# Transformer trunk with delta-rule mixer, mixture of experts and attention layers

A Trainium2 kernel in raw Bass, and a series of changes to it. Each change is traced through the code, then its result is given.

Most of the weights are packed into 358 tiles of `stream`, and SP loads these tiles in order into the 12 slots of `ring`. Each load raises that slot's `full` semaphore by 16, and PE raises `free` once for each tile it has finished with. PE runs the matmuls into eight PSUM banks, ACT evaluates table functions and evacuates banks, and DVE does the elementwise work and the reductions, with named semaphores ordering the engines. In the expert section PE fills banks 0 to 3 with gate and up products, ACT and DVE turn them into `hid`, and PE accumulates the down products of all 32 experts in banks 4 to 7. Those four banks are first set by matmuls of a zeroed piece of `arena`, and `hid_ok` counts both that zeroing and each `hid` write.

## The inputs

The reference program's inputs, by name, type and shape:

~~~text
x: float32 [1, 256, 1024]
c: float32 [1, 1024]
ctx: float32 [1, 256, 1024]
c_ctx: float32 [1024]
w_mod: float32 [1, 1024, 6144]
b_mod: float32 [1, 6144]
norm1_g: float32 [1, 1024]
w_in: float32 [1, 1024, 2576]
conv_w: float32 [1, 3, 3, 1536]
a_log: float32 [1, 2, 4]
dt_bias: float32 [1, 2, 4]
onorm_g: float32 [1, 128]
w_out: float32 [1, 1024, 1024]
norm2_g: float32 [1, 1024]
w_group: float32 [1, 1024, 4]
b_group: float32 [1, 4]
w_router: float32 [1, 1024, 32]
b_router: float32 [1, 32]
w_gate: float32 [1, 32, 1024, 512]
w_up: float32 [1, 32, 1024, 512]
w_down: float32 [1, 32, 512, 1024]
final_g: float32 [1024]
mem_2: float32 [1, 256, 1024]
positions_2: int32 [1, 256]
mix_pre_g_2: float32 [2, 1024]
mix_post_g_2: float32 [2, 1024]
w_in_2: float32 [2, 1024, 1952]
mla_cq_g_2: float32 [2, 384]
mla_ckv_g_2: float32 [2, 256]
mla_w_uq_2: float32 [2, 384, 768]
mla_w_ukv_2: float32 [2, 256, 1024]
sgu_norm_g_2: float32 [2, 4, 64]
sgu_w_s_2: float32 [2, 4, 128, 128]
sgu_b_s_2: float32 [2, 4, 128]
diff_lam_q1_2: float32 [2, 32]
diff_lam_k1_2: float32 [2, 32]
diff_lam_q2_2: float32 [2, 32]
diff_lam_k2_2: float32 [2, 32]
diff_sub_g_2: float32 [2, 64]
w_mix_out_2: float32 [2, 1024, 1024]
mem_pre_g_2: float32 [2, 1024]
mem_post_g_2: float32 [2, 1024]
mem_kv_g_2: float32 [2, 1024]
mem_w_q_2: float32 [2, 1024, 1024]
mem_w_kv_2: float32 [2, 1024, 2048]
mem_w_o_2: float32 [2, 1024, 1024]
ffn_pre_g_2: float32 [2, 1024]
ffn_post_g_2: float32 [2, 1024]
ffn_w_up_2: float32 [2, 1024, 5632]
ffn_conv_w_2: float32 [2, 3, 5632]
ffn_conv_b_2: float32 [2, 5632]
ffn_w_down_2: float32 [2, 2816, 1024]
~~~

## The kernel

This version passes the check below. Parts that the changes do not touch are left out, as marked.

~~~python
from contextlib import ExitStack
import concourse.bass as bass
from concourse import mybir
F32 = mybir.dt.float32
I32 = mybir.dt.int32
ALU = mybir.AluOpType
ACT = mybir.ActivationFunctionType
AX = mybir.AxisListType
P = 128
D = 1024
T = 256
TT = T // P
KC = D // P
EPS = 1e-6
H1 = 4
NEXP, NGRP, EPG = 32, 4, 8
DFF = 2816
GRID_R, GRID_W = 4, 64
PW = GRID_W + 2
SLOT = 2048
SLOTS = 12
NEG = -1.0e30
LEVELS = [1, 2, 4, 8, 16, 32, 64]
MLA_H, MLA_D, MLA_R = 8, 96, 32
DIFF_H = 4
XH = 4
N_FREQ = 24
LAYERS = 2
FFN_PAIRS = DFF // 256
S_MOD, S_IN, S_OUT = 24, 10, 4
S_EXP = 6
S_PRE = S_MOD + S_IN + S_OUT
S_MOE = S_EXP * NEXP
S_LAYER = 8 + 2 + 1 + 4 + 4 + 8 + 4 + 3 * FFN_PAIRS
S_ALL = S_PRE + S_MOE + LAYERS * S_LAYER
def offsets(sizes):
    at, out = 0, {}
    for name, n in sizes:
        out[name] = (at, n)
        at += n
    return out, at
PAR_1 = [("norm1", KC), ("norm2", KC), ("final", KC), ("bmod", 6 * KC), ("c", 2 * KC), ("conv", 9 * 12),
         ("onorm", 1), ("wgates", KC * 16), ("wroute", KC * 36)]
PAR_L = [("mix_pre", KC), ("mix_post", KC), ("cq", 3), ("ckv", 2), ("mem_pre", KC), ("mem_post", KC),
         ("mem_kv", KC), ("ffn_pre", KC), ("ffn_post", KC), ("fconv", 3 * 44), ("fbias", 44), ("sgu_b", 4)]
PAR, N_PAR = offsets(PAR_1 + [(f"{n}{l}", k) for l in range(LAYERS) for n, k in PAR_L])
ROW_1 = [("alog", 8), ("dtb", 8), ("bgroup", 4), ("brouter", 32)]
ROW_L = [("sgu_g", 256), ("sub_g", 64), ("lam", 128)]
ROW, N_ROW = offsets(ROW_1 + [(f"{n}{l}", k) for l in range(LAYERS) for n, k in ROW_L])
CST, N_CST = offsets([("ident", P), ("ones", P), ("cum0", P), ("cum1", P), ("neg0", P), ("neg1", P),
                      ("lev0", P * len(LEVELS)), ("lev1", P * len(LEVELS)), ("dftc", 2 * P),
                      ("invf", N_FREQ), ("first4", 4), ("first8", 8)])
def constants():
    import numpy as np
    c = np.zeros((P, N_CST), np.float32)
    def put(name, a):
        o, n = CST[name]
        c[:, o:o + n] = np.asarray(a, np.float64).reshape(P, n)
# ... lines 59 to 77 left out
    put("invf", np.tile(np.concatenate([f1, f2]), (P, 1)))
    put("first4", np.tile(np.arange(4, 0, -1), (P, 1)))
    put("first8", np.tile(np.arange(8, 0, -1), (P, 1)))
    return c, np.ascontiguousarray(dft, np.float32)
def trunk_kernel(nc, stream, par_d, row_d, cst_d, dft_d, xc_d, mem_d, pos_d, sguw_d, out_d):
    ctx = ExitStack()
    with ctx:
        def sb(name, shape, dt=F32):
            return ctx.enter_context(nc.sbuf_tensor(name, shape, dt))
        def sem(name):
            return ctx.enter_context(nc.semaphore(name))
        ring = sb("ring", [P, SLOTS, SLOT])
        cst = sb("cst", [P, N_CST])
        par = sb("par", [P, N_PAR])
# ... lines 92 to 94 left out
        ipos = sb("ipos", [P, TT], I32)
        arena = sb("arena", [P, 19456])
        ps = ctx.enter_context(nc.psum_tensor("ps", [P, 8, 512], F32))
        def view(t, at, *dims):
            n = 1
            for d in dims:
                n *= d
            v = t[:, at:at + n]
            if len(dims) == 2:
                v = v.rearrange("p (a b) -> p a b", a=dims[0])
            elif len(dims) == 3:
                v = v.rearrange("p (a b c) -> p a b c", a=dims[0], b=dims[1])
            return v
        def C(name, *dims):
            o, n = CST[name]
            return view(cst, o, *(dims or (n,)))
        def PR(name, *dims):
            o, n = PAR[name]
            return view(par, o, *(dims or (n,)))
        def RW(name, *dims):
            o, n = ROW[name]
            return view(row, o, *(dims or (n,)))
        ident, ones = C("ident"), C("ones")
        sm_at = [0]
        def S(*dims):
            n = 1
            for d in dims:
                n *= d
            v = view(small, sm_at[0], *dims)
            sm_at[0] += n
            assert sm_at[0] <= 1400
            return v
        def bank(b, *dims):
            n = 1
            for d in dims:
                n *= d
            k = -(-n // 512)
            v = ps[:, b:b + k, :].rearrange("p a b -> p (a b)")[:, 0:n]
            if len(dims) == 2:
                v = v.rearrange("p (a b) -> p a b", a=dims[0])
            elif len(dims) == 3:
                v = v.rearrange("p (a b c) -> p a b c", a=dims[0], b=dims[1])
            return v
        def over(a, shape, axis=1):
            return a.unsqueeze(axis).to_broadcast(shape)
        def wA(s, c, half, kc=KC):
            n = SLOT // kc
            return ring[:, s % SLOTS, c * n + half * P:c * n + half * P + P]
        def wB(s, c, lo, n, kc=KC, width=None):
            w = width or SLOT // kc
            return ring[:, s % SLOTS, c * w + lo:c * w + lo + n]
        silu_c = S(KC, 2)
        mods = S(6 * KC, 2)
# ... lines 148 to 169 left out
        def A(at, *dims):
            return view(arena, at, *dims)
        ctxT = A(0, KC, T)
        gate_w = PR("wgates", KC, 16)
# ... lines 174 to 193 left out
        rs = A(4096, 2 * T)
        wrow = A(4608, NEXP, T)
        diag = A(12800, 4, T)
        hid = A(14848, 4, T)
        sg = A(15872, 2, 2, T)
        h = h2
        memN = A(4608, KC, T)
        cat = A(6656, KC, T)
        yb = A(8704, KC, T)
        cv = A(8704, 5, T)
        krt = A(9984, TT, 32)
        zt = A(10048, TT, 512)
        dt_ = A(11072, TT, 768)
        qt = A(12608, TT, 768)
        kc = A(14144, TT, 768)
        vt = A(15680, TT, 512)
        QT, KT = A(0, MLA_H, T), A(2048, MLA_H, T)
        rtmp = A(16704, 4, TT * 8 * 16)
        rtk = A(17728, 4, TT * 16)
        Pb = [A(16704, TT, T), A(17216, TT, T), A(13120, TT, T), A(13632, TT, T)]
        PTb = [A(17728, TT, T), A(18240, TT, T)]
        ot = A(18752, TT, 256)
        dqT, dkT = A(8704, 2, T), A(9216, 2, T)
        ob = A(12608, TT, 256)
        sguw = A(14144, 4, P)
        xc2 = A(14656, TT, 256)
        memn = A(8704, KC, T)
        vm = A(10752, TT, D)
        qm = A(12800, KC, T)
        km = A(0, KC, T)
        ca = A(8704, 2, 4, T)
        fT = A(10752, 2, 2, T)
        ld_par, ld_x, ld_mem, ld_dft, ld_sgu, out_done = [sem(f"ld{i}") for i in range(6)]
        full = [sem(f"slot_full{i}") for i in range(SLOTS)]
        free = sem("slots_free")
        v_step, a_step, zeroed = sem("v_step"), sem("a_step"), sem("zeroed")
        sq_ok, ss_ps, h_ok, x_ok = sem("sq_ok"), sem("ss_ps"), sem("h_ok"), sem("x_ok")
        root_ok = sem("root_ok")
        silu_c_ok, mod_ps, mods_ok = sem("silu_c_ok"), sem("mod_ps"), sem("mods_ok")
        proj_ps, proj_ev = sem("proj_ps"), sem("proj_ev")
        conv_ok, act_ok = sem("conv_ok"), sem("act_ok")
        l2_sq, l2_ps, l2_ok = sem("l2_sq"), sem("l2_ps"), sem("l2_ok")
        gate_v, gate_a, gate_ps = sem("gate_v"), sem("gate_a"), sem("gate_ps")
        four_ps, four_g, four_cat = sem("four_ps"), sem("four_g"), sem("four_cat")
        gdn = {n: sem("gdn_" + n) for n in ("rows", "gb", "kk", "pre", "exp", "eq", "m", "ct", "u", "uc", "vv", "d",
                                            "tr", "tok", "nw", "nwc", "vn", "vnc", "st", "S")}
        o_sq, o_ps, o_ok = sem("o_sq"), sem("o_ps"), sem("o_ok")
        rt_ps, rt_v, rt_a, rt_w = sem("rt_ps"), sem("rt_v"), sem("rt_a"), sem("rt_w")
        dg_ok, wr_ps, wr_ok = sem("dg_ok"), sem("wr_ps"), sem("wr_ok")
        gu_ps, sg_ok, hid_ok, moe_ps = sem("gu_ps"), sem("sg_ok"), sem("hid_ok"), sem("moe_ps")
        up_w = sem("sg_up")
        rope_v, rope_a = sem("rope_v"), sem("rope_a")
        mem_sq, mem_ok = sem("mem_sq"), sem("mem_ok")
        qk_ok, tq_ps, tq_ev = sem("qk_ok"), sem("tq_ps"), sem("tq_ev")
        sc_ps, max_ok, exp_ok, p_ok, pt_ps, pt_ev, o2_ps, o2_ev = [
            sem("at_" + n) for n in ("sc", "max", "exp", "p", "pt", "ptev", "o", "oev")]
        ln_ok, mix_ps, ob_ok = sem("ln_ok"), sem("mix_ps"), sem("ob_ok")
        ot_ok, tc_ps, cat_ok = sem("ot_ok"), sem("tc_ps"), sem("cat_ok")
        memn_ok = sem("memn_ok")
        up_ps, tap_ok, conv2_ok, gelu_ok, f_ok, ffn_ps, y_ok = [
            sem("ffn_" + n) for n in ("up", "tap", "conv", "gelu", "f", "y", "yev")]
        block = ctx.enter_context(nc.Block())
        @block.sync
        def _(sp):
            for n in range(SLOTS):
                sp.dma_start(ring[:, n, :], stream[n]).then_inc(full[n], 16)
            with sp.Fori(1, S_ALL // SLOTS) as r:
                for j in range(SLOTS):
                    sp.wait_ge(free, r * SLOTS + (j - SLOTS + 1))
                    sp.dma_start(ring[:, j, :], stream[r * SLOTS + j]).then_inc(full[j], 16)
            for n in range(S_ALL // SLOTS * SLOTS, S_ALL):
                sp.wait_ge(free, n - SLOTS + 1)
                sp.dma_start(ring[:, n % SLOTS, :], stream[n]).then_inc(full[n % SLOTS], 16)
        @block.gpsimd
        def _(pool):
            pool.wait_ge(h_ok, 1)
            nc.gpsimd.memset(arena[:, 6144:12960], 0.0).then_inc(zeroed, 1)
        def new_step(eng, step):
            n = [0]
            def link(ins):
                n[0] += 1
                ins.then_inc(step, 1)
                eng.wait_ge(step, n[0])
            return link
        def new_signal(eng):
            counts = {}
            def signal(ins, s, wait=True):
                counts[s.name] = counts.get(s.name, 0) + 1
                ins.then_inc(s, 1)
                if wait:
                    eng.wait_ge(s, counts[s.name])
                return counts[s.name]
            return signal
        @block.tensor
        def _(pe):
            pend = [0]
            pos = [0]
            jobs = [0]
            def mm(out, lhsT, rhs, start=True, stop=True, inc=None, tr=False, skip=False):
                if tr:
                    i = nc.tensor.transpose(out, lhsT, rhs)
                else:
                    i = nc.tensor.matmul(out, lhsT, rhs, start=start, stop=stop, skip_group_check=skip)
                if inc is not None:
                    i.then_inc(inc, 1)
                elif pend[0]:
                    i.then_inc(free, pend[0])
                    pend[0] = 0
                return i
            def arrive():
                n = pos[0]
                pe.wait_ge(full[n % SLOTS], 16 * (n // SLOTS + 1))
                pos[0] += 1
                return n
            def release():
                pend[0] += 1
            def job_bank():
                j = jobs[0]
                if j >= 4:
                    pe.wait_ge(proj_ev, j - 3)
                jobs[0] += 1
                return j % 4
            def job_a(s, half, mov, n, kc=KC):
                out = bank(job_bank(), n)
                for c in range(kc):
                    mm(out, wA(s, c, half, kc), mov[:, c, :], c == 0, c == kc - 1,
                       proj_ps if c == kc - 1 else None)
            def job_b(s, src, t0, lo, n, tiles=1, kc=KC, width=None):
                b = job_bank()
                for t in range(tiles):
                    for c in range(kc):
                        last = c == kc - 1
                        mm(bank(b, tiles * n)[:, t * n:t * n + n], src[:, c, t0 + t * P:t0 + t * P + P],
                           wB(s, c, lo, n, kc, width), c == 0, last, proj_ps if last and t == tiles - 1 else None)
            norms = [0]
            def sum_squares(parts, n):
                norms[0] += 1
                pe.wait_ge(sq_ok, norms[0])
                if norms[0] > 1:
                    pe.wait_ge(h_ok, norms[0] - 1)
                for k, (v, chunks) in enumerate(parts):
                    for i, c in enumerate(chunks):
                        last = i == len(chunks) - 1
                        mm(bank(4, len(parts) * n)[:, k * n:k * n + n], ones, v[:, c, :], i == 0, last,
                           ss_ps if last and k == len(parts) - 1 else None)
            pe.wait_ge(ld_par, 48)
            sum_squares([(sqA, range(KC))], 2 * T)
            pe.wait_ge(silu_c_ok, 1)
            with pe.Fori(0, S_MOD // SLOTS) as r:
                for j in range(SLOTS):
                    pe.wait_ge(full[j], r * 16 + 16)
                    for half in range(2):
                        for c in range(KC):
                            i = nc.tensor.matmul(ps[:, 5, bass.ds(r * (4 * SLOTS) + (4 * j + 2 * half), 2)],
                                                 wA(j, c, half), silu_c[:, c, :], start=c == 0, stop=c == KC - 1)
                    i.then_inc(free, 1)
            pos[0] = S_MOD
            mm(bank(6, 1), ident, ident[:, 0:1], inc=mod_ps)
# ... lines 352 to 391 left out
            for s in range(4):
                tiles = (s, s ^ 1)
                xs = s >= 2
                def heads(b, lhsT, rhs, sig=None):
                    for hd in range(H1):
                        mm(bank(b, H1, P)[:, hd, :], lhsT(hd), rhs(hd), inc=sig if hd == H1 - 1 else None)
                if s == 0:
                    pe.wait_ge(four_cat, 4)
                for d in range(2):
# ... lines 401 to 404 left out
                    mm(bank(2 + d, 512), ones, bU[:, d].rearrange("p h i -> p (h i)"), inc=gdn["gb"])
                    heads(4 + d, lambda hd: kT[:, hd, tk], lambda hd: kT[:, hd, tk], None if xs else gdn["kk"])
                    if xs:
                        heads(6 + d, lambda hd: kT[:, hd, tk], lambda hd: qT[:, hd, tq], gdn["kk"])
                for d in range(2):
                    pe.wait_ge(gdn["ct"], 14 * s + d + 1)
                    for hd in range(H1):
                        mm(bank(d, H1, P)[:, hd, :], bC[:, d, hd, :], ident, tr=True,
                           inc=gdn["u"] if hd == H1 - 1 else None)
                for v in range(1, len(LEVELS)):
                    for d in range(2):
                        pe.wait_ge(gdn["ct"], 14 * s + 2 * v + d + 1)
                        pe.wait_ge(gdn["d"], 14 * s + 2 * (v - 1) + d + 1)
                        heads(d, lambda hd: bC[:, d, hd, :], lambda hd: bD[:, d, hd, :], gdn["u"])
                    for d in range(2):
                        pe.wait_ge(gdn["uc"], 12 * s + 2 * (v - 1) + d + 1)
                        if v < len(LEVELS) - 1:
                            heads(2 + d, lambda hd: bT[:, d, hd, :], lambda hd: bU[:, d, hd, :])
                        heads(4 + d, lambda hd: bU[:, d, hd, :], lambda hd: bT[:, d, hd, :], gdn["vv"])
                for d in range(2):
                    for hd in range(H1):
                        mm(bank(d, H1, P)[:, hd, :], kT[:, hd, tiles[d] * P:tiles[d] * P + P], ident, tr=True)
                    for hd in range(H1):
                        mm(bank(6 + d, H1, P)[:, hd, :], vT[:, hd, tiles[d] * P:tiles[d] * P + P], ident, tr=True,
                           inc=gdn["tr"] if hd == H1 - 1 else None)
                for d in range(2):
                    pe.wait_ge(gdn["d"], 14 * s + 12 + d + 1)
                    pe.wait_ge(gdn["tok"], 2 * s + d + 1)
                    heads(2 + d, lambda hd: bM[:, d, hd, :], lambda hd: bT[:, d, hd, :], gdn["nw"])
                for d in range(2):
                    pe.wait_ge(gdn["nwc"], 2 * s + d + 1)
                    pe.wait_ge(gdn["S"], 2 * s + d + 1)
                    for hd in range(H1):
                        mm(bank(4 + d, H1, P)[:, hd, :], bT[:, d, hd, :], bD[:, d, hd, :], True, False)
                        mm(bank(4 + d, H1, P)[:, hd, :], bU[:, d, hd, :], bS[:, d, hd, :], False, True,
                           inc=gdn["vn"] if hd == H1 - 1 else None)
                for d in range(2):
                    pe.wait_ge(gdn["vnc"], 2 * s + d + 1)
                    if xs:
                        for hd in range(H1):
                            mm(bank(6 + d, H1, P)[:, hd, :], bS[:, d, hd, :], bQ[:, d, hd, :], True, False)
                            mm(bank(6 + d, H1, P)[:, hd, :], bV[:, d, hd, :], bA[:, d, hd, :], False, True)
                    heads(d, lambda hd: bC[:, d, hd, :], lambda hd: bV[:, d, hd, :], gdn["st"])
            pe.wait_ge(o_sq, 1)
            for k in range(2):
                mm(bank(2 + k, 512), ones, sqo[:, 2 * k:2 * k + 2, :].rearrange("p h t -> p (h t)"),
                   inc=o_ps if k else None)
            pe.wait_ge(o_ok, 1)
            for k in range(S_OUT):
                s = arrive()
                for half in range(2):
                    b = job_bank()
                    for c in range(KC):
                        mm(bank(b, T), wA(s, c, half), catF[:, c, :] if c < 4 else oT[:, c - 4, :], c == 0, c == KC - 1,
                           proj_ps if c == KC - 1 else None)
                release()
            sum_squares([(sq, range(KC))], T)
            pe.wait_ge(h_ok, norms[0])
            rw = PR("wroute", KC, 36)
            b = job_bank()
            for t in range(TT):
                for c in range(KC):
                    mm(bank(b, TT, 36)[:, t, :], h2[:, c, t * P:t * P + P], rw[:, c, :], c == 0, c == KC - 1,
                       proj_ps if c == KC - 1 and t == 1 else None)
            for g in range(NEXP // 2):
                pe.wait_ge(dg_ok, g + 1)
                if g >= 2:
                    pe.wait_ge(wr_ok, g - 1)
                mm(bank(g % 2, 512), ones, diag[:, g % 2 * 2:g % 2 * 2 + 2, :].rearrange("p e t -> p (e t)"), inc=wr_ps)
            zero_l, zero_r = arena[:, 12800:12928], arena[:, 12928:13440]
            pe.wait_ge(hid_ok, 1)
            for b in range(4):
                mm(bank(4 + b, 512), zero_l, zero_r, True, False, skip=True)
            p0 = pos[0]
            assert p0 == S_PRE and not pend[0]
            with pe.Fori(0, NEXP // 2) as i:
                for u in range(2):
                    for j in range(2):
                        pe.wait_ge(hid_ok, i * 4 + (2 * u + j))
                        for w in range(2):
                            n = p0 + 6 * u + 2 * j + w
                            pe.wait_ge(full[n % SLOTS], i * 16 + 16 * (n // SLOTS + 1))
                            for half in range(2):
                                for c in range(KC):
                                    last = c == KC - 1
                                    mm(bank(2 * j + w, 2, T)[:, half, :], wA(n, c, half), h2[:, c, :], c == 0, last,
                                       gu_ps if last and half and w else None)
                            if w == 0:
                                release()
                        release()
                    for kk in range(2):
                        pe.wait_ge(hid_ok, i * 4 + (2 * u + kk + 2))
                        for o in range(KC):
                            n = p0 + 6 * u + 4 + o // 4
                            if kk == 0 and o % 4 == 0:
                                pe.wait_ge(full[n % SLOTS], i * 16 + 16 * (n // SLOTS + 1))
                            for k in (2 * kk, 2 * kk + 1):
                                ins = nc.tensor.matmul(
                                    bank(4 + o // 2, 2, T)[:, o % 2, :],
                                    ring[:, n % SLOTS, k * 512 + o % 4 * P:k * 512 + o % 4 * P + P], hid[:, k, :],
                                    start=False, stop=False, skip_group_check=True)
                                if pend[0]:
                                    ins.then_inc(free, pend[0])
                                    pend[0] = 0
                            if kk == 1 and o % 4 == 3:
                                ins.then_inc(free, 1)
            pos[0] = p0 + S_MOE
            mm(bank(0, 1), ident, ident[:, 0:1], inc=moe_ps)
            sum_squares([(sq, range(KC))], T)
            pe.wait_ge(mem_sq, 1)
            for c in range(KC):
                mm(bank(5, T), ones, cat[:, c, :], c == 0, c == KC - 1, inc=moe_ps if c == KC - 1 else None)
            for l in range(LAYERS):
                sum_squares([(sq, range(KC))], T)
                pe.wait_ge(h_ok, norms[0])
                h_ready = [norms[0]]
                for k in range(8):
                    s = arrive()
                    if k < 3:
                        for half in range(2 if k < 2 else 1):
                            job_a(s, half, h, T)
                        if k == 2:
                            job_b(s, h, 0, P, 32, tiles=2)
                    else:
                        job_b(s, h, 0, 0, T, tiles=2)
                    release()
                sum_squares([(sq, range(3)), (sq, range(3, 5))], T)
                pe.wait_ge(h_ok, norms[0])
                for k in range(2):
                    s = arrive()
                    for t in range(TT):
                        job_b(s, cv, t * P, 0, 384, kc=3, width=384)
                    release()
                s = arrive()
                for t in range(TT):
                    for n in range(2):
                        job_b(s, cv[:, 3:5, :], t * P, n * 512, 512, kc=2, width=1024)
                release()
                tq0 = 10 * l
                for k in range(10):
                    if k >= 4:
                        pe.wait_ge(tq_ev, tq0 + k - 3)
                    if k == 0:
                        pe.wait_ge(qk_ok, 3 * l + 1)
                    if k == 4:
                        pe.wait_ge(qk_ok, 3 * l + 2)
                    if k == 8:
                        pe.wait_ge(qk_ok, 3 * l + 3)
                    if k < 8:
                        src = qt if k < 4 else kc
                        for hh in range(2):
                            hd = 2 * (k % 4) + hh
                            for t in range(TT):
                                mm(bank(4 + k % 4, 2, T)[0:MLA_D, hh, t * P:t * P + P],
                                   src[:, t, hd * MLA_D:hd * MLA_D + MLA_D], ident, tr=True,
                                   inc=tq_ps if hh and t else None)
                    else:
                        for c in range(2):
# ... lines 563 to 609 left out
                def attention(units):
                    scores(16 * l + units[0], units[0] % 2, units[0])
                    for u in units:
                        if u + 1 in units:
                            scores(16 * l + u + 1, (u + 1) % 2, u + 1)
                        values(16 * l + u, u % 2, u)
# ... lines 616 to 659 left out
                def up(i):
                    f = FFN_PAIRS * l + i
                    if f >= 2:
                        pe.wait_ge(f_ok, f - 1)
                    for w in range(2):
                        s = arrive()
                        for half in range(2):
                            for c in range(KC):
                                last = c == KC - 1
                                mm(bank(2 * (f % 2) + w, 2, T)[:, half, :], wA(s, c, half), h[:, c, :], c == 0, last,
                                   up_ps if last and half and w else None)
                        release()
                def down(i):
                    f = FFN_PAIRS * l + i
                    s = arrive()
                    pe.wait_ge(f_ok, f + 1)
                    for o in range(KC):
                        for k in range(2):
                            mm(bank(4 + o // 2, 2, T)[:, o % 2, :],
                               ring[:, s % SLOTS, k * 1024 + o * P:k * 1024 + o * P + P], fT[:, f % 2, k, :],
                               i == 0 and k == 0 and o % 2 == 0, False, skip=True,
                               inc=ffn_ps if i == FFN_PAIRS - 1 and k and o == KC - 1 else None)
                    release()
# ... lines 683 to 690 left out
        def _(act):
# ... lines 692 to 697 left out
            A_ = nc.scalar.activation
            signal = new_signal(act)
            jobs, norms = [0], [0]
            def take():
                act.wait_ge(proj_ps, jobs[0] + 1)
                jobs[0] += 1
                return (jobs[0] - 1) % 4
            def evac(dst, src, fn=ACT.Copy, done=True):
                i = A_(dst, src, fn)
                if done:
                    i.then_inc(proj_ev, 1)
            def squares(dst, src, after=None):
                norms[0] += 1
                if after is not None:
                    act.wait_ge(h_ok, after)
                A_(dst, src, ACT.Square).then_inc(sq_ok, 1)
            def root(dst, src, n):
                return A_(dst, src, ACT.Sqrt, scale=1.0 / n, bias=EPS)
            def norm_root(dst=rs[:, 0:T]):
                act.wait_ge(ss_ps, norms[0])
                root(dst, bank(4, T), D).then_inc(root_ok, 1)
# ... lines 719 to 744 left out
            def smooth(j):
                act.wait_ge(conv_ok, j + 1)
                v = qT[:, j, :] if j < 4 else kT[:, j - 4, :] if j < 8 else vT[:, j - 8, :]
                A_(v, v, ACT.Silu).then_inc(act_ok, 1)
# ... lines 749 to 809 left out
            for g in range(NEXP // 2):
                act.wait_ge(wr_ps, g + 1)
                A_(wrow[:, 2 * g:2 * g + 2, :], bank(g % 2, 2, T), ACT.Copy).then_inc(wr_ok, 1)
            with act.Fori(0, NEXP // 2) as i:
                for u in range(2):
                    for j in range(2):
# ... lines 816 to 871 left out
                def exps(u):
                    g, q = g0 + u, u % 2
                    act.wait_ge(max_ok, g + 1)
                    scale = (MLA_D if u < 8 else 32 if u < 12 else 256) ** -0.5
                    n = 4 if 8 <= u < 12 else 2
                    for k in range(n):
                        i = A_(Pb[2 * (k // 2) + q][:, k % 2, :], bank(2 * q + k // 2, TT, T)[:, k % 2, :], ACT.Exp,
                               bias=nmx[:, q, k:k + 1], scale=scale, accum_out=rsum[:, q, k:k + 1])
                    i.then_inc(exp_ok, 1)
# ... lines 881 to 892 left out
                def attention(units):
                    exps(units[0])
                    for u in units:
                        if u + 1 in units:
                            exps(u + 1)
                        outs(u)
# ... lines 899 to 950 left out
        def _(dve):
            V = nc.vector
            link = new_step(dve, v_step)
            signal = new_signal(dve)
            MUL, ADD, SUB, MAX = ALU.mult, ALU.add, ALU.subtract, ALU.max
            def tt(out, a, b, op=MUL):
                return V.tensor_tensor(out, a, b, op)
            def ts(out, a, s1, op0, s2=None, op1=None):
                return V.tensor_scalar(out, a, s1, s2, op0, op1) if op1 is not None else V.tensor_scalar(out, a, s1, None, op0)
            def stt(out, a, s1, b, op0=MUL, op1=ADD):
                return V.scalar_tensor_tensor(out, a, s1, b, op0, op1)
            roots = [0]
            def rstd(v):
                roots[0] += 1
                dve.wait_ge(root_ok, roots[0])
                link(V.reciprocal(v, v))
# ... lines 967 to 1045 left out
            for s in range(4):
# ... lines 1047 to 1049 left out
                def per_head(v, d):
                    return over(v[:, d, tiles[d], :], full_h, 2)
# ... lines 1052 to 1058 left out
                for d in range(2):
                    dve.wait_ge(gdn["kk"], 2 * s + d + 1)
                    dve.wait_ge(gdn["exp"], 2 * s + d + 1)
                    link(tt(bM[:, d], bank(4 + d, H1, P), bC[:, d]))
# ... lines 1063 to 1094 left out
                            link(tt(o, o, bank(6 + d, H1, P), ADD))
                    link(tt(bS[:, d], bS[:, d], per_head(et, d)))
                    signal(tt(bS[:, d], bS[:, d], bank(d, H1, P), ADD), gdn["S"])
            rstd(rso)
            link(tt(oT, oT, rso))
            signal(stt(oT, oT, PR("onorm"), zT, MUL, MUL), o_ok)
            for c in range(KC):
                dve.wait_ge(proj_ev, 21 + c + 1)
                i = stt(xT[:, c, :], yb[:, c, :], mods[:, 2 * KC + c, 0:1], xT[:, c, :])
            signal(i, x_ok)
            def pre_norm(dst, g, b=None, src=xT, n=KC):
                rstd(rs[:, 0:T])
                link(tt(sq, src[:, :, :], over(rs[:, 0:T], [P, KC, T])))
                for c in range(KC):
                    i = ts(dst[:, c, :], sq[:, c, :], g[:, c:c + 1], MUL) if b is None else \
                        ts(dst[:, c, :], sq[:, c, :], g[:, c:c + 1], MUL, b(c), ADD)
                signal(i, h_ok)
            def post_norm(g):
                rstd(rs[:, 0:T])
                link(tt(yb, yb, over(rs[:, 0:T], [P, KC, T])))
                for c in range(KC):
                    i = stt(xT[:, c, :], yb[:, c, :], g[:, c:c + 1], xT[:, c, :])
                signal(i, h_ok)
            pre_norm(h2, mul2, lambda c: mods[:, 3 * KC + c, 0:1])
            dve.wait_ge(proj_ev, 30)
            m, den, m1, m2, w1, w2, dd = r1v[:, 0], r1v[:, 1], r1v[:, 3], r1v[:, 4], r1v[:, 5], r1v[:, 6], r1v[:, 2]
            lg, le = logits[:, :, 0:4], logits[:, :, 4:36]
            link(tt(lg, lg, over(RW("bgroup"), [P, TT, 4]), ADD))
            link(tt(le, le, over(RW("brouter"), [P, TT, 32]), ADD))
            def col(v, n):
                return over(v, [P, TT, n], 2)
            def first_max(onehot, mxv, src, tmp, first, n):
                link(V.tensor_reduce(mxv, src, axis=AX.X, op=MAX))
                link(tt(tmp, src, col(mxv, n), ALU.is_ge))
                link(tt(tmp, tmp, over(C(first), [P, TT, n])))
                link(V.tensor_reduce(den, tmp, axis=AX.X, op=MAX))
                link(tt(onehot, tmp, col(den, n), ALU.is_equal))
            first_max(r4b, m, lg, r4a, "first4", 4)
            link(tt(r4a, lg, col(m, 4), SUB))
            link(tt(elp.rearrange("p t (g e) -> p t g e", g=4), le.rearrange("p t (g e) -> p t g e", g=4),
                    r4b.unsqueeze(3).to_broadcast([P, TT, 4, 8])))
            link(V.tensor_reduce(r8a, elp.rearrange("p t (g e) -> p t e g", g=4), axis=AX.X, op=ADD))
            first_max(r8b, m1, r8a, r8c, "first8", 8)
            link(stt(r8a, r8b, NEG, r8a))
            first_max(r8c, m2, r8a, r8c, "first8", 8)
            signal(tt(dd, m2, m1, SUB), rt_v)
            dve.wait_ge(rt_a, 1)
            link(V.tensor_reduce(den, r4a, axis=AX.X, op=ADD))
            link(ts(w1, dd, 1.0, ADD))
            link(tt(w1, w1, den))
            link(V.reciprocal(w1, w1))
            link(tt(w2, w1, dd))
            link(tt(r8b, r8b, col(w1, 8)))
            link(tt(r8c, r8c, col(w2, 8)))
            link(tt(r8b, r8b, r8c, ADD))
            for t in range(TT):
                link(tt(comb[:, t, :].rearrange("p (g e) -> p g e", g=4), over(r4b[:, t, :], [P, 4, 8], 2),
                        over(r8b[:, t, :], [P, 4, 8])))
            for g in range(NEXP // 2):
                if g >= 2:
                    dve.wait_ge(wr_ps, g - 1)
                for e in range(2):
                    i = tt(diag[:, g % 2 * 2 + e, :].rearrange("p (t j) -> p t j", t=TT), over(ident, [P, TT, P]),
                           over(comb[:, :, 2 * g + e], [P, TT, P], 2))
                i.then_inc(dg_ok, 1)
            dve.wait_ge(wr_ok, NEXP // 2)
            V.memset(arena[:, 12800:13440], 0.0).then_inc(hid_ok, 1)
            with dve.Fori(0, NEXP // 2) as i:
                for u in range(2):
                    for j in range(2):
                        dve.wait_ge(sg_ok, i * 4 + (2 * u + j + 1))
                        tt(sg[:, j], sg[:, j], bank(2 * j + 1, 2, T)).then_inc(up_w, 1)
                        dve.wait_ge(up_w, i * 4 + (2 * u + j + 1))
                        tt(hid[:, 2 * j:2 * j + 2, :], sg[:, j],
                           over(arena[:, bass.ds(i * (2 * T) + (4608 + u * T), T)], [P, 2, T])).then_inc(hid_ok, 1)
            dve.wait_ge(moe_ps, 1)
            for c in range(KC):
                i = stt(xT[:, c, :], bank(4 + c // 2, 2, T)[:, c % 2, :], mods[:, 5 * KC + c, 0:1], xT[:, c, :])
            signal(i, x_ok)
            pre_norm(xT, PR("final"))
            rstd(rs[:, T:2 * T])
            signal(tt(memN, memN, over(rs[:, T:2 * T], [P, KC, T])), mem_ok)
            for l in range(LAYERS):
                n0 = 3 + 7 * l
                g0 = 16 * l
                e0 = 30 + 55 * l
                pre_norm(h, PR(f"mix_pre{l}"))
                rstd(rs)
                for c in range(5):
                    g = PR(f"cq{l}")[:, c:c + 1] if c < 3 else PR(f"ckv{l}")[:, c - 3:c - 2]
                    i = stt(cv[:, c, :], cv[:, c, :], g, rs[:, 0:T] if c < 3 else rs[:, T:2 * T], MUL, MUL)
                signal(i, h_ok)
                dve.wait_ge(proj_ev, e0 + 8)
                vv = zt[:, :, 256:512].rearrange("p t (g c) -> p t g c", g=4)
                s8 = [P, TT, 4, 64]
                st, stb = [x.rearrange("p (t g) -> p t g", t=TT) for x in (st8, st8b)]
                tmp = A(16704, TT, 4, 64)
                link(V.tensor_reduce(st, vv, axis=AX.X, op=ADD))
                link(ts(st8, st8, 1.0 / 64, MUL))
                link(tt(vv, vv, st.unsqueeze(3).to_broadcast(s8), SUB))
                link(tt(tmp, vv, vv))
                signal(V.tensor_reduce(stb, tmp, axis=AX.X, op=ADD), ln_ok)
                rstd(st8b)
                link(tt(vv, vv, stb.unsqueeze(3).to_broadcast(s8)))
                link(tt(zt[:, :, 256:512], zt[:, :, 256:512], over(RW(f"sgu_g{l}"), [P, TT, 256])))
                def rotate(x1, x2, c, s, o1, o2, t, put=None):
                    tt(t[0], x1, c)
                    tt(t[1], x2, s)
                    tt(t[2], x2, c)
                    link(tt(t[3], x1, s))
                    put = put or (lambda v: v)
                    tt(o1, put(t[0]), put(t[1]), SUB)
                    return tt(o2, put(t[2]), put(t[3]), ADD)
                def table(v, lo, n, k):
                    return v[:, :, lo:lo + n].unsqueeze(2).to_broadcast([P, TT, k, n])
                dve.wait_ge(proj_ev, e0 + 15)
                qv = qt.rearrange("p t (h d) -> p t h d", d=MLA_D)
                kv = kc.rearrange("p t (h d) -> p t h d", d=MLA_D)
                t8 = [rtmp[:, k].rearrange("p (t h d) -> p t h d", t=TT, h=8) for k in range(4)]
                i = rotate(qv[:, :, :, 64:80], qv[:, :, :, 80:96], table(cosx, 0, 16, 8), table(sinx, 0, 16, 8),
                           qv[:, :, :, 64:80], qv[:, :, :, 80:96], t8)
                signal(i, qk_ok)
                dve.wait_ge(proj_ev, e0 + 19)
                tk = [rtk[:, k].rearrange("p (t d) -> p t d", t=TT) for k in range(4)]
                i = rotate(krt[:, :, 0:16], krt[:, :, 16:32], cosx[:, :, 0:16], sinx[:, :, 0:16],
                           kv[:, :, :, 64:80], kv[:, :, :, 80:96], tk,
                           lambda v: v.unsqueeze(2).to_broadcast([P, TT, 8, 16]))
                signal(i, qk_ok)
                dv = dt_[:, :, 0:512].rearrange("p t (u d) -> p t u d", d=32)
                t16 = [rtmp[:, k].rearrange("p (t h d) -> p t h d", t=TT, h=16) for k in range(4)]
                i = rotate(dv[:, :, :, 0:8], dv[:, :, :, 8:16], table(cosx, 16, 8, 16), table(sinx, 16, 8, 16),
                           dv[:, :, :, 0:8], dv[:, :, :, 8:16], t16)
                signal(i, qk_ok)
                def maxima(u):
                    g, q = g0 + u, u % 2
                    dve.wait_ge(sc_ps, g + 1)
                    n = 4 if 8 <= u < 12 else 2
                    scale = (MLA_D if u < 8 else 32 if u < 12 else 256) ** -0.5
                    link(V.tensor_reduce(mx[:, q, 0:n], bank(2 * q, n, T), axis=AX.X, op=MAX))
                    signal(ts(nmx[:, q, 0:n], mx[:, q, 0:n], -scale, MUL), max_ok, False)
# ... lines 1235 to 1250 left out
                def attention(units):
                    maxima(units[0])
                    for u in units:
                        if u + 1 in units:
                            maxima(u + 1)
                        normalize(u)
# ... lines 1257 to 1301 left out
def rows_of(v, k):
    return v.reshape(-1, k, 128).transpose(2, 0, 1).reshape(128, -1)
def tiles(w, n):
    k, m = w.shape
    return w.reshape(k // 128, 128, m // n, n).transpose(2, 1, 0, 3).reshape(m // n, 128, -1)
def kernel(**inputs):
    import numpy as np
    import concourse.bacc as bacc
    from concourse.bass_utils import run_bass_kernel_spmd
    a = {k: np.asarray(v) for k, v in inputs.items()}
    stream = np.zeros((S_ALL, P, SLOT), np.float32)
    at = [0]
    def put(t):
        stream[at[0]:at[0] + t.shape[0], :, :t.shape[2]] = t
        at[0] += t.shape[0]
    put(tiles(a["w_mod"][0], 256))
# ... lines 1318 to 1324 left out
    for l in range(LAYERS):
# ... lines 1326 to 1342 left out
        put(down[FFN_PAIRS - 1:])
    assert at[0] == S_ALL
    par = np.zeros((P, N_PAR), np.float32)
    row = np.zeros((P, N_ROW), np.float32)
    def set_par(name, v):
        o, n = PAR[name]
        par[:, o:o + n] = v
    def set_row(name, v):
        o, n = ROW[name]
        row[:, o:o + n] = v.reshape(1, n)
# ... lines 1353 to 1376 left out
    def chan(v):
        return v.T.reshape(KC, P, T).transpose(1, 0, 2)
    cst, dft = constants()
    arrays = {
        "stream": stream, "par": par, "row": row, "cst": cst, "dft": dft,
        "xc": np.stack([chan(a["ctx"][0]), chan(a["x"][0])]),
        "mem": chan(a["mem_2"][0]),
# ... lines 1384 to 1389 left out
    for k, v in arrays.items():
        args.append(nc.dram_tensor(k, v.shape, mybir.dt.from_np(v.dtype), kind="ExternalInput").ap())
    out = nc.dram_tensor("out_y", (P, KC, T), F32, kind="ExternalOutput").ap()
# ... lines 1393 to 1397 left out
~~~

## The check

Each version is built for the chip and then run in the instruction-level simulator with its race detector on. The run must end, and the outputs must be finite and agree with the reference within bounds. A version can fail by a data race (a PSUM bank conflict among them), a semaphore race, a deadlock, NaN or inf, wrong values, a read of memory that it has not written, or a refusal by the build. The simulator fills memory that was never written with NaN and refuses most reads of bytes that still belong to an earlier tile.

## Change 1, to the kernel above

~~~diff
--- before.py
+++ after.py
@@ -257,10 +257,10 @@
         def _(sp):
             for n in range(SLOTS):
                 sp.dma_start(ring[:, n, :], stream[n]).then_inc(full[n], 16)
-            with sp.Fori(1, S_ALL // SLOTS) as r:
+            with sp.Fori(0, S_ALL // SLOTS - 1) as r:
                 for j in range(SLOTS):
-                    sp.wait_ge(free, r * SLOTS + (j - SLOTS + 1))
-                    sp.dma_start(ring[:, j, :], stream[r * SLOTS + j]).then_inc(full[j], 16)
+                    sp.wait_ge(free, r * SLOTS + (j + 1))
+                    sp.dma_start(ring[:, j, :], stream[r * SLOTS + (SLOTS + j)]).then_inc(full[j], 16)
             for n in range(S_ALL // SLOTS * SLOTS, S_ALL):
                 sp.wait_ge(free, n - SLOTS + 1)
                 sp.dma_start(ring[:, n % SLOTS, :], stream[n]).then_inc(full[n % SLOTS], 16)
@@ -472,7 +472,7 @@
                     pe.wait_ge(wr_ok, g - 1)
                 mm(bank(g % 2, 512), ones, diag[:, g % 2 * 2:g % 2 * 2 + 2, :].rearrange("p e t -> p (e t)"), inc=wr_ps)
             zero_l, zero_r = arena[:, 12800:12928], arena[:, 12928:13440]
-            pe.wait_ge(hid_ok, 1)
+            pe.wait_ge(hid_ok, 2)
             for b in range(4):
                 mm(bank(4 + b, 512), zero_l, zero_r, True, False, skip=True)
             p0 = pos[0]
@@ -480,7 +480,7 @@
             with pe.Fori(0, NEXP // 2) as i:
                 for u in range(2):
                     for j in range(2):
-                        pe.wait_ge(hid_ok, i * 4 + (2 * u + j))
+                        pe.wait_ge(hid_ok, i * 4 + (2 * u + j + 1))
                         for w in range(2):
                             n = p0 + 6 * u + 2 * j + w
                             pe.wait_ge(full[n % SLOTS], i * 16 + 16 * (n // SLOTS + 1))
@@ -493,7 +493,7 @@
                                 release()
                         release()
                     for kk in range(2):
-                        pe.wait_ge(hid_ok, i * 4 + (2 * u + kk + 2))
+                        pe.wait_ge(hid_ok, i * 4 + (2 * u + kk + 3))
                         for o in range(KC):
                             n = p0 + 6 * u + 4 + o // 4
                             if kk == 0 and o % 4 == 0:
@@ -1158,7 +1158,8 @@
                            over(comb[:, :, 2 * g + e], [P, TT, P], 2))
                 i.then_inc(dg_ok, 1)
             dve.wait_ge(wr_ok, NEXP // 2)
-            V.memset(arena[:, 12800:13440], 0.0).then_inc(hid_ok, 1)
+            V.memset(arena[:, 12800:12928], 0.0).then_inc(hid_ok, 1)
+            V.memset(arena[:, 12928:13440], 0.0).then_inc(hid_ok, 1)
             with dve.Fori(0, NEXP // 2) as i:
                 for u in range(2):
                     for j in range(2):
~~~

The change rebases the `sp.Fori` prefetch loop to start at zero, splits the `V.memset` over `arena[:, 12800:13440]` into two that each increment `hid_ok`, and raises three PE waits on `hid_ok` by one. Two things are to be checked: whether every wait on `hid_ok` still covers the `hid` write it guards, and whether each `free` threshold and `stream` index matches its old value.

Number the experts e = 2i + u. The two memsets bring `hid_ok` to 2, and expert e's write of pair j brings it to 2e + j + 3. `pe.wait_ge(hid_ok, i * 4 + (2 * u + kk + 3))` asks for 2e + kk + 3, the write of the very half that pass kk reads. `pe.wait_ge(hid_ok, i * 4 + (2 * u + j + 1))` asks for 2e + j + 1, the write of pair j by expert e - 1, which follows DVE's read of `bank(2 * j + 1, 2, T)`. `pe.wait_ge(hid_ok, 2)` asks for both memsets, which meet at column 12928 and so cover `zero_l` and `zero_r`. Each wait covers its write.

`S_ALL` is 38 + 192 + 128 = 358, so `S_ALL // SLOTS` is 29. The old counter ran from 1 to 28 and the new one runs from 0 to 27. With r one lower, the old threshold 12r + j - 11 becomes 12r + j + 1, and the old index 12r + j becomes 12r + 12 + j. Those are the new expressions. The loop still loads tiles 12 to 347, and the tail starts at 348.

Verdict: it passes the check.

Result: the version passed the check.

## Change 2, on top of change 1

~~~diff
--- before.py
+++ after.py
@@ -257,10 +257,10 @@
         def _(sp):
             for n in range(SLOTS):
                 sp.dma_start(ring[:, n, :], stream[n]).then_inc(full[n], 16)
-            with sp.Fori(0, S_ALL // SLOTS - 1) as r:
+            with sp.Fori(1, S_ALL // SLOTS) as r:
                 for j in range(SLOTS):
-                    sp.wait_ge(free, r * SLOTS + (j + 1))
-                    sp.dma_start(ring[:, j, :], stream[r * SLOTS + (SLOTS + j)]).then_inc(full[j], 16)
+                    sp.wait_ge(free, r * SLOTS + (j - SLOTS + 1))
+                    sp.dma_start(ring[:, j, :], stream[r * SLOTS + j]).then_inc(full[j], 16)
             for n in range(S_ALL // SLOTS * SLOTS, S_ALL):
                 sp.wait_ge(free, n - SLOTS + 1)
                 sp.dma_start(ring[:, n % SLOTS, :], stream[n]).then_inc(full[n % SLOTS], 16)
~~~

The change makes the `sp.Fori` prefetch loop start at 1 again and rewrites its `free` wait and `stream` index in terms of that counter. Two things are to be checked: whether `r * SLOTS + (j - SLOTS + 1)` asks for exactly the releases that empty slot `j` of `ring`, and whether the loop's bounds and `stream[r * SLOTS + j]` load every tile once before the tail loop.

The DMA for slot j on trip r carries tile n = 12r + j. The slot's previous occupant is tile n - 12, which is the (n - 11)th tile of the stream. PE adds one to `free` per tile, in stream order: 24 in the modulation loop, then one for each later `release()` or `ins.then_inc(free, 1)`. The Trainium skill's page on TensorE says matmuls start and end in program order, so a release carried by a later matmul means the tile's own reads are over. The threshold `r * SLOTS + (j - SLOTS + 1)` equals n - 11. It asks for exactly the release that empties slot j.

The first loop loads tiles 0 to 11. `S_ALL` is 358, so `sp.Fori(1, S_ALL // SLOTS)` takes r from 1 to 28, and `stream[r * SLOTS + j]` walks tiles 12 to 347. The tail starts at `S_ALL // SLOTS * SLOTS`, which is 348, and ends at 357, with the same threshold n - 11. Every tile is loaded once and in order. At tile 12 the threshold is 1, which PE reaches after its first modulation tile.

Verdict: it passes the check.

Result: the version passed the check.

## Change 3, on top of change 1

~~~diff
--- before.py
+++ after.py
@@ -480,7 +480,7 @@
             with pe.Fori(0, NEXP // 2) as i:
                 for u in range(2):
                     for j in range(2):
-                        pe.wait_ge(hid_ok, i * 4 + (2 * u + j + 1))
+                        pe.wait_ge(hid_ok, i * 4 + (2 * u + j))
                         for w in range(2):
                             n = p0 + 6 * u + 2 * j + w
                             pe.wait_ge(full[n % SLOTS], i * 16 + 16 * (n // SLOTS + 1))
~~~

The change lowers by one the PE wait on `hid_ok` ahead of each gate and up matmul group in the expert loop, leaving the other two waits alone. Two things are to be checked: whether ACT and DVE have finished with banks `2 * j` and `2 * j + 1` before PE rewrites them, and whether the preceding expert's `kk` waits on `hid_ok` order those reads.

With e = 2i + u, DVE handles pair j by waiting on `sg_ok` for the gate half in `sg[:, j]`, reading `bank(2 * j + 1, 2, T)`, waiting on `up_w`, and writing `hid`. The `hid_ok` increment of that write follows the uses of both banks. Two memsets come first, so expert e - 1's pair j gives count 2e + j + 1. The lowered wait asks for 2e + j, one short, so it does not by itself prove that the banks are free.

Before it reaches expert e, PE has gone through expert e - 1's pass kk = 1, whose wait `i * 4 + (2 * u + kk + 3)` comes to 2(e - 1) + 4 = 2e + 2. That is the count after both `hid` writes of expert e - 1. PE waits in program order, so both pairs of banks are already free, and the lowered wait adds nothing needed.

Expert 0 has no predecessor, but `pe.wait_ge(hid_ok, 2)` stands before the loop. The memsets behind it follow `dve.wait_ge(proj_ev, 30)` and `dve.wait_ge(wr_ok, NEXP // 2)`, so the earlier projection and `wrow` evacuations are complete.

Verdict: it passes the check.

Result: the version passed the check.

## Change 4, to the kernel above

~~~diff
--- before.py
+++ after.py
@@ -257,10 +257,10 @@
         def _(sp):
             for n in range(SLOTS):
                 sp.dma_start(ring[:, n, :], stream[n]).then_inc(full[n], 16)
-            with sp.Fori(1, S_ALL // SLOTS) as r:
+            with sp.Fori(0, S_ALL // SLOTS - 1) as r:
                 for j in range(SLOTS):
-                    sp.wait_ge(free, r * SLOTS + (j - SLOTS + 1))
-                    sp.dma_start(ring[:, j, :], stream[r * SLOTS + j]).then_inc(full[j], 16)
+                    sp.wait_ge(free, r * SLOTS + (j + 1))
+                    sp.dma_start(ring[:, j, :], stream[r * SLOTS + (SLOTS + j)]).then_inc(full[j], 16)
             for n in range(S_ALL // SLOTS * SLOTS, S_ALL):
                 sp.wait_ge(free, n - SLOTS + 1)
                 sp.dma_start(ring[:, n % SLOTS, :], stream[n]).then_inc(full[n % SLOTS], 16)
~~~

The change runs the `sp.Fori` prefetch loop from 0 to `S_ALL // SLOTS - 1` and shifts its `free` wait and `stream` index by `SLOTS`. Two things are to be checked: whether `r * SLOTS + (j + 1)` holds each DMA until slot `j` of `ring` has been released, and whether the loop and the tail together load every `stream` tile once, in order.

On trip r the DMA into `ring[:, j, :]` carries tile 12r + 12 + j, and the tile it replaces is 12r + j, the (12r + j + 1)th of the stream. PE gives `free` one count per tile, in order. In the expert loop, for example, the four gate and up tiles are released in turn through `release()`, and the two down tiles at `o` equal to 3 and 7 of the second pass. A `free` count of `r * SLOTS + (j + 1)` is thus reached only when tile 12r + j has been given up. Slot j is empty when the DMA starts, and the earlier load of it has landed, because PE waited for `full` before reading it.

`S_ALL` is 38 + 192 + 128 = 358 and `S_ALL // SLOTS` is 29, so r runs from 0 to 27. The index `r * SLOTS + (SLOTS + j)` starts at 12 and ends at 27 * 12 + 12 + 11 = 347. The first loop has loaded tiles 0 to 11, and the tail loads 348 to 357. Nothing is skipped or loaded twice, and each slot's `full` count still rises by 16 per visit.

Verdict: it passes the check.

Result: the version passed the check.

## Change 5, to the kernel above

~~~diff
--- before.py
+++ after.py
@@ -1158,7 +1158,8 @@
                            over(comb[:, :, 2 * g + e], [P, TT, P], 2))
                 i.then_inc(dg_ok, 1)
             dve.wait_ge(wr_ok, NEXP // 2)
-            V.memset(arena[:, 12800:13440], 0.0).then_inc(hid_ok, 1)
+            V.memset(arena[:, 12800:12928], 0.0).then_inc(hid_ok, 1)
+            V.memset(arena[:, 12928:13440], 0.0).then_inc(hid_ok, 1)
             with dve.Fori(0, NEXP // 2) as i:
                 for u in range(2):
                     for j in range(2):
~~~

The change splits the `V.memset` over `arena[:, 12800:13440]` into two memsets, each incrementing `hid_ok`, and leaves every wait on `hid_ok` as it was. Two things are to be checked: whether `pe.wait_ge(hid_ok, 1)` covers both `zero_l` and `zero_r`, and whether the `kk` wait in the expert loop still guarantees that the `hid` half it reads has been written.

The first memset writes `arena[:, 12800:12928]` and takes `hid_ok` to 1; the second writes `arena[:, 12928:13440]` and takes it to 2. PE stands at `pe.wait_ge(hid_ok, 1)` and then reads `zero_l`, columns 12800 to 12927, and `zero_r`, columns 12928 to 13439. Count 1 covers `zero_l` alone. PE's preceding waits on `wr_ok` reach 14, while DVE starts the memsets only after 16, so no other line orders the second memset before the matmul. PE reads `zero_r` while DVE may still be writing it, which is a data race.

The `kk` wait is a second fault. For expert e = 2i + u, the write of pair j now brings `hid_ok` to 2e + j + 3, but `i * 4 + (2 * u + kk + 2)` asks for 2e + kk + 2. For expert 0 and kk = 0 that is 2, met by the memsets before any `hid` write, so the down matmuls can read `hid` too early.

The zeroing matmuls precede the expert loop in PE's program, so the race on `zero_r` is met first.

Verdict: it fails with a data race.

Result: the version failed with a data race.

~~~text
RaceCondition: Single-core race (core 0)
READ(arena) without proper synchronization with prior op WRITE(arena) which is DVE instruction #538, but this READ is only synchronized with DVE instructions through #537.
Prior Instruction I-7630 : DVE Memset out=[dt.float32@arena_set+12928:[[19456, 128], [1, 512]]] mode=Const constant=0  update:S[hid_ok]++1
Current Instruction I-2066 :  PE Matmult wait:S[hid_ok]>=1 out=[dt.float32@ps_set+2048:[[4096, 128], [1, 512]]] in=[dt.float32@arena_set+12928:[[19456, 128], [1, 512]], dt.float32@arena_set+12800:[[19456, 128], [1, 128]]] start_tensor_calc=True stop_tensor_calc=False tile_size=(128, 128) tile_position=(0, 0) 
~~~
